# A change to a kernel

A Trainium2 kernel in Tile for eight cores. Each change is traced through the code before it is run; then its result is given, and at the end why.

## The inputs

From the reference program:

~~~python
D_MODEL = 1024
BATCH = 1
SEQ = 1024
DEPTH = 1
MIX_WIDTH = D_MODEL
ATT_WIDTH = MIX_WIDTH // 2
GMLP_WIDTH = MIX_WIDTH - ATT_WIDTH
ATT_HEAD_DIM = 64
N_ATT_HEADS = ATT_WIDTH // ATT_HEAD_DIM
N_GMLP_GROUPS = 8
GMLP_GROUP_DIM = GMLP_WIDTH // N_GMLP_GROUPS
CHUNK = 128
Q_BLOCK = 128
D_FF = 2816
CONV_WIDTH = 3
EPS = 1e-6
Q_END = ATT_WIDTH
K_END = 2 * ATT_WIDTH
V_END = 3 * ATT_WIDTH
U_END = V_END + GMLP_WIDTH
G_END = U_END + GMLP_WIDTH
IN_COLS = G_END + N_ATT_HEADS
kernel_name = "fox_gmlp_convffn_hybrid"
_drawn_inputs = setup_float32
def setup_float32(seed: int = 0) -> dict:
    key = jax.random.key(0)
    ks = jax.random.split(key, 16)
    f32 = jnp.float32
    x = jax.random.normal(ks[0], (BATCH, SEQ, D_MODEL), f32)
    norm_mix_g = 1.0 + 0.02 * jax.random.normal(ks[1], (DEPTH, D_MODEL), f32)
    w_in = jax.random.normal(ks[2], (DEPTH, D_MODEL, IN_COLS), f32) * D_MODEL ** -0.5
    b_forget = 2.0 + 0.5 * jax.random.normal(ks[3], (DEPTH, N_ATT_HEADS), f32)
    gmlp_norm_g = 1.0 + 0.02 * jax.random.normal(ks[4], (DEPTH, GMLP_WIDTH), f32)
    w_spatial = jax.random.normal(ks[5], (DEPTH, N_GMLP_GROUPS, CHUNK, CHUNK), f32) * CHUNK ** -0.5
    b_spatial = 1.0 + 0.1 * jax.random.normal(ks[6], (DEPTH, N_GMLP_GROUPS, CHUNK), f32)
    w_out = jax.random.normal(ks[7], (DEPTH, MIX_WIDTH, D_MODEL), f32) * MIX_WIDTH ** -0.5
    norm_ffn_g = 1.0 + 0.02 * jax.random.normal(ks[8], (DEPTH, D_MODEL), f32)
    w_up = jax.random.normal(ks[9], (DEPTH, D_MODEL, 2 * D_FF), f32) * D_MODEL ** -0.5
    conv_w = jax.random.normal(ks[10], (DEPTH, CONV_WIDTH, 2 * D_FF), f32) * CONV_WIDTH ** -0.5
    conv_b = 0.01 * jax.random.normal(ks[11], (DEPTH, 2 * D_FF), f32)
    w_down = jax.random.normal(ks[12], (DEPTH, D_FF, D_MODEL), f32) * D_FF ** -0.5
    norm_final_g = 1.0 + 0.02 * jax.random.normal(ks[13], (D_MODEL,), f32)
    return {"x": x, "norm_mix_g": norm_mix_g, "w_in": w_in, "b_forget": b_forget,
            "gmlp_norm_g": gmlp_norm_g, "w_spatial": w_spatial, "b_spatial": b_spatial,
            "w_out": w_out, "norm_ffn_g": norm_ffn_g, "w_up": w_up, "conv_w": conv_w,
            "conv_b": conv_b, "w_down": w_down, "norm_final_g": norm_final_g}
def setup_float32(seed=0):
    import zlib
    import numpy as np
    out = dict(_drawn_inputs(seed))
    spreads = {}
    factors = {'norm_mix_g': 3.543,
     'gmlp_norm_g': 8.0,
     'norm_ffn_g': 4.552,
     'conv_b': 22.153,
     'norm_final_g': 7.537}
    for name, (base, spread) in spreads.items():
        noise = np.random.default_rng([zlib.crc32(name.encode()), seed]).standard_normal(out[name].shape)
        drawn = base * np.exp(spread * noise) if base else spread * noise
        out[name] = __import__('jax').numpy.asarray(drawn.astype(out[name].dtype))
    for name, factor in factors.items():
        out[name] = (out[name] * factor).astype(out[name].dtype)
    return out
def setup_inputs():
    return {k: jnp.asarray(v).astype(jnp.bfloat16) for k, v in setup_float32(0).items()}
~~~

## The kernel

This version passes the check below.

~~~python
import concourse.bass as bass
from concourse import mybir
from concourse.libnrt import PhysicalAddress
from concourse.replica_groups import get_dma_mask_from_physical, logical_to_physical_core_id
from concourse.kernels.custom_comms.mesh import tile_mesh_allgather_device, tile_mesh_alltoall_device
AF = mybir.ActivationFunctionType
ALU = mybir.AluOpType
AX = mybir.AxisListType
BF = mybir.dt.bfloat16
F32 = mybir.dt.float32
G8 = [list(range(8))]
EPS = 1e-6
NEG = -1.0e30
def input_shard_spec():
    eight = ("core_a", "core_b", "hbm")
    return {
        "w_spatial": (None, eight, None, None),
        "b_spatial": (None, eight, None),
        "gmlp_norm_g": (None, eight),
        "b_forget": (None, eight),
    }
def kernel(tc, ins, outs):
    nc = tc.nc
    out = outs[0][0]
    x = ins["x"][0]
    w_in = ins["w_in"][0]
    w_out = ins["w_out"][0]
    w_up = ins["w_up"][0]
    w_down = ins["w_down"][0]
    with tc.sbuf_pool(name="sb", bufs=1) as sb, tc.sbuf_pool(name="wk", bufs=2) as wk, tc.psum_pool(
        name="pp", bufs=8
    ) as pp:
        TAGS = {"ps": 5, "nat": 2, "po": 1}
        def ps(dt=F32, shape=(128, 512), tag="ps"):
            return pp.tile(list(shape), dt, tag=tag, name=tag, bufs=TAGS[tag])
        identf = sb.tile([128, 128], F32, name="identf")
        ident = sb.tile([128, 128], BF, name="ident")
        triu = sb.tile([128, 128], F32, name="triu")
        onesf = sb.tile([128, 128], F32, name="onesf")
        onesb = sb.tile([1, 128], BF, name="onesb")
        maskq = sb.tile([128, 128], BF, name="maskq")
        pairs = sb.tile([128, 128], F32, name="pairs")
        epst = sb.tile([128, 1], F32, name="epst")
        zb = sb.tile([128, 512], BF, name="zb")
        w_in_sb = sb.tile([128, 8, 321], BF, name="w_in_sb", tag="early0")
        w_out_sb = sb.tile([128, 8, 1024], BF, name="w_out_sb")
        w_up_sb = sb.tile([128, 8, 704], BF, name="w_up_sb")
        w_dn_sb = [sb.tile([128, 3, 1024], BF, name=f"wd{r}") for r in range(6)] + [None, None]
        xt = sb.tile([128, 4, 1024], BF, name="xt", tag="early1")
        xr = [sb.tile([128, 512], BF, name=f"xr{h}") for h in range(2)]
        rows = sb.tile([17, 128], BF, name="rows")
        prow = sb.tile([1, 1024 + 65], BF, name="prow")
        cw = sb.tile([4, 704], BF, name="cw")
        wsp = sb.tile([128, 128], BF, name="wsp")
        gate = sb.tile([1, 8], BF, name="gate")
        nc.scalar.preload_act_table_set("natural_log_exp_and_others")
        nc.sync.dma_start(out=xt[:, 0, :], in_=x[0:128, :])
        nc.sync.dma_start(out=xt[:, 1, :], in_=x[128:256, :])
        nc.sync.dma_start(out=rows[0:8, :], in_=ins["norm_mix_g"][0].rearrange("(t p) -> t p", p=128))
        nc.sync.dma_start(out=xt[:, 2, :], in_=x[256:384, :])
        nc.sync.dma_start(out=rows[8:16, :], in_=ins["norm_ffn_g"][0].rearrange("(t p) -> t p", p=128))
        nc.sync.dma_start(out=rows[16:17, :], in_=ins["b_spatial"][0])
        nc.sync.dma_start(out=xt[:, 3, :], in_=x[384:512, :])
        pid = nc.sync.partition_id()
        nc.vector.memset(zb[:], 0.0)
        nc.vector.memset(identf[:], 0.0)
        nc.vector.memset(onesf[:], 1.0)
        nc.vector.memset(onesb[:], 1.0)
        nc.vector.memset(epst[:], EPS)
        nc.gpsimd.affine_select(out=identf[:], in_=identf[:], compare_op=ALU.not_equal, fill=1.0, base=0,
                                pattern=[[-1, 128]], channel_multiplier=1)
        nc.vector.tensor_copy(ident[:], identf[:])
        nc.gpsimd.affine_select(out=maskq[:], in_=zb[:, 0:128], compare_op=ALU.is_ge, fill=NEG, base=0,
                                pattern=[[-1, 128]], channel_multiplier=1)
        nc.gpsimd.affine_select(out=triu[:], in_=onesf[:], compare_op=ALU.is_ge, fill=0.0, base=0,
                                pattern=[[1, 128]], channel_multiplier=-1)
        nc.vector.tensor_copy(pairs[:], identf[:])
        nc.vector.tensor_copy(pairs[0:64, 64:128], identf[0:64, 0:64])
        nc.vector.tensor_copy(pairs[64:128, 0:64], identf[64:128, 64:128])
        def load_xr(h):
            for c in range(2):
                nc.sync.dma_start(out=xr[h][c * 64:(c + 1) * 64, :],
                                  in_=x[bass.ds(pid * 64 + h * 512, 64), c * 512:(c + 1) * 512])
        w_in_v = w_in.rearrange("(t p) c -> p t c", p=128)
        def load_w_in():
            nc.sync.dma_start(out=w_in_sb[:, :, 320:321], in_=w_in_v[:, :, bass.ds(pid + 2560, 1)])
            for dst, src in ((128, 1536), (192, 2048), (256, 1024), (0, 0), (64, 512)):
                nc.sync.dma_start(out=w_in_sb[:, :, dst:dst + 64], in_=w_in_v[:, :, bass.ds(pid * 64 + src, 64)])
        nc.gpsimd.dma_start(out=prow[:, 0:64], in_=ins["gmlp_norm_g"][:, :])
        nc.gpsimd.dma_start(out=prow[:, 64:65], in_=ins["b_forget"][:, :])
        nc.gpsimd.dma_start(out=wsp[:], in_=ins["w_spatial"][0, 0])
        nc.gpsimd.dma_start(out=prow[:, 65:65 + 1024], in_=ins["norm_final_g"][:].unsqueeze(0))
        def load_cw():
            for a in range(2):
                nc.sync.dma_start(out=cw[0:3, a * 352:(a + 1) * 352],
                                  in_=ins["conv_w"][0][:, bass.ds(pid * 352 + a * 2816, 352)])
                nc.sync.dma_start(out=cw[3:4, a * 352:(a + 1) * 352],
                                  in_=ins["conv_b"][0:1, bass.ds(pid * 352 + a * 2816, 352)])
        def load_w_out():
            for r in range(0, 8, 4):
                for a in range(2):
                    w_o = w_out[a * 512 + r * 64:a * 512 + r * 64 + 256, :].rearrange("(r p) n -> p r n", p=64)
                    nc.sync.dma_start(out=w_out_sb[a * 64:(a + 1) * 64, r:r + 4], in_=w_o)
        def load_w_up():
            w_up_v = w_up.rearrange("(t p) c -> p t c", p=128)
            for a in range(2):
                nc.sync.dma_start(out=w_up_sb[:, :, a * 352:(a + 1) * 352],
                                  in_=w_up_v[:, :, bass.ds(pid * 352 + a * 2816, 352)])
        def load_w_dn(r0, r1):
            for r in range(r0, r1):
                if r >= 6:
                    w_dn_sb[r] = sb.tile([128, 3, 1024], BF, name=f"wd{r}", tag=f"early{r - 6}")
                nc.sync.dma_start(out=w_dn_sb[r][:, 0:2, :],
                                  in_=w_down[r * 352:r * 352 + 256, :].rearrange("(t p) n -> p t n", p=128))
                nc.sync.dma_start(out=w_dn_sb[r][0:96, 2, :], in_=w_down[r * 352 + 256:r * 352 + 352, :])
        def hold(i, ap):
            nc.sync.dma_start(out=gate[:, i:i + 1], in_=ap)
        par = sb.tile([128, 17], F32, name="par")
        bc65 = sb.tile([128, 65], F32, name="bc65")
        wsT = sb.tile([128, 128], BF, name="wsT")
        def params0():
            p0 = ps()
            nc.tensor.matmul(p0[:, 0:17], lhsT=rows[:], rhs=ident[0:17, 0:17], start=True, stop=True)
            nc.vector.tensor_copy(par[:], p0[:, 0:17])
        def params1():
            p1 = ps()
            nc.tensor.matmul(p1[:, 0:65], lhsT=onesb[:], rhs=prow[:, 0:65], start=True, stop=True)
            nc.vector.tensor_copy(bc65[:], p1[:, 0:65])
            p2 = ps(BF, (128, 1024))
            nc.tensor.transpose(p2[:, 0:128], wsp[:], ident[:])
            nc.vector.tensor_tensor(wsT[:], p2[:, 0:128], triu[:], ALU.mult)
        qa = sb.tile([66, 1024], BF, name="qa")
        ka = sb.tile([66, 1024], BF, name="ka")
        vaug = sb.tile([128, 8, 65], BF, name="vaug")
        uv = sb.tile([128, 8, 128], BF, name="uv")
        z = sb.tile([128, 8], F32, name="z")
        nlf = sb.tile([128, 8], F32, name="nlf")
        pref = sb.tile([128, 9], F32, name="pref")
        chl = sb.tile([128, 8, 2], BF, name="chl")
        mixN = [sb.tile([128, 4, 128], BF, name=f"mixN{h}") for h in range(2)]
        mixT = [sb.tile([128, 512], BF, name=f"mixT{h}") for h in range(2)]
        mixr = [sb.tile([128, 8, 64], BF, name=f"mixr{h}") for h in range(2)]
        h2 = [sb.tile([128, 512], F32, name=f"h2_{h}") for h in range(2)]
        hs0 = [sb.tile([128, 512], BF, name=f"hs0_{h}") for h in range(2)]
        hs = [sb.tile([128, 512], BF, name=f"hsend{h}") for h in range(2)]
        xT = [sb.tile([128, 8, 512], BF, name=f"xT{h}", tag=f"xT{h}") for h in range(2)]
        hr = [sb.tile([128, 8, 512], BF, name=f"hrecv{h}") for h in range(2)]
        hc = sb.tile([128, 6, 2 + 1024], BF, name="hc")
        acts = [sb.tile([128, 3, 512], BF, name=f"acts{h}") for h in range(2)]
        actr = [sb.tile([128, 8, 3, 64], BF, name=f"actr{h}") for h in range(2)]
        osend = [sb.tile([128, 512], BF, name=f"os{h}") for h in range(2)]
        cwT = sb.tile([128, 6, 4], F32, name="cwT")
        gfin = sb.tile([128, 512], F32, name="gfin")
        def fills():
            nc.vector.memset(pref[:, 0:1], 0.0)
            nc.gpsimd.memset(qa[64:66, :], 1.0)
            nc.gpsimd.memset(vaug[:, :, 64:65], 1.0)
            nc.gpsimd.memset(hc[:, :, 0:2], 0.0)
            for h in range(2):
                nc.gpsimd.memset(acts[h][96:128, 2, :], 0.0)
        def rsqrt_mean(dst, src, dim):
            nc.scalar.activation(dst, src, AF.Ln, scale=1.0 / dim, bias=epst[:])
            nc.scalar.activation(dst, dst, AF.Exp, scale=-0.5)
        def sumsq(src):
            junk = wk.tile([128, 512], BF, name="junk2", tag="junk2")
            s1 = wk.tile([128, 1], F32, name="s1", tag="s1")
            nc.scalar.activation(junk[:], src, AF.Square, accum_out=s1[:])
            return s1
        def row_rstd(s1, pr=None):
            p = ps()
            nc.tensor.matmul(p[:, 0:1], lhsT=(pairs if pr is None else pr)[:], rhs=s1[:], start=True, stop=True)
            s3 = wk.tile([128, 1], F32, name="s3", tag="s3")
            rsqrt_mean(s3[:], p[:, 0:1], 1024.0)
            return s3
        nts = {}
        def nt_hn(key, src, s3):
            nts[key] = wk.tile([128, 512], BF, name="hn", tag="hn")
            nc.vector.tensor_scalar(nts[key][:], src, s3[:], None, ALU.mult)
        def nt_tr(key):
            tp = ps(BF, (128, 4, 2, 64))
            for d in range(4):
                nc.tensor.transpose(tp[:, d], nts[key][:, d * 128:(d + 1) * 128], ident[:])
            nts[key] = tp
        def nt_ev(key, gain, dst):
            nc.vector.tensor_tensor(dst.rearrange("p (c d f) -> p d c f", c=2, d=4), nts[key][:],
                                    gain.rearrange("p (c d) -> p d c", c=2).unsqueeze(3).to_broadcast(
                                        [128, 4, 2, 64]), ALU.mult)
        def gather(dst, src):
            tile_mesh_allgather_device(tc, dst, src, "R p f -> S p R f", replica_groups=G8)
        xs = {}
        def x_sq(t):
            junk = wk.tile([128, 1024], BF, name="junk4", tag="junk4", bufs=1)
            s1 = wk.tile([128, 1], F32, name="s1x", tag="s1x", bufs=4)
            s3 = wk.tile([128, 1], F32, name="s3x", tag="s3x", bufs=4)
            nc.scalar.activation(junk[:], xt[:, t, :], AF.Square, accum_out=s1[:])
            rsqrt_mean(s3[:], s1[:], 1024.0)
            xs[t] = s3
        def x_hn(t):
            hn = wk.tile([128, 1024], BF, name="hn4", tag="pt", bufs=3)
            nc.vector.tensor_scalar(hn[:], xt[:, t, :], xs[t][:], None, ALU.mult)
            xs[t] = hn
        def x_tr(t):
            tp = ps(BF, (128, 8, 128))
            for k in range(8):
                nc.tensor.transpose(tp[:, k], xs[t][:, k * 128:(k + 1) * 128], ident[:])
            xs[t] = tp
        def x_ev(t):
            nc.vector.tensor_tensor(xT[0][:, :, t * 128:(t + 1) * 128], xs[t][:],
                                    par[:, 0:8].unsqueeze(2).to_broadcast([128, 8, 128]), ALU.mult)
        def stage0_send(h):
            nt_ev("x", par[:, 0:8], hs0[h][:])
            tile_mesh_allgather_device(tc, xT[h][:].rearrange("p k (r f) -> p k r f", r=8),
                                       hs0[h][:].rearrange("p (k f) -> p k f", k=8), "R p k f -> S p k R f",
                                       replica_groups=G8)
        def warm(n, src):
            p = ps()
            for i in range(n):
                nc.tensor.matmul(p[:], lhsT=ident[:], rhs=src, start=(i == 0), stop=(i == n - 1))
        pns = {}
        def nat(h, t):
            if t % 2 == 0:
                pns[h, t // 2] = ps(F32, (128, 2, 193), "nat")
            pn = pns[h, t // 2]
            for kt in range(8):
                nc.tensor.matmul(pn[:, t % 2, :], lhsT=xT[h][:, kt, t * 128:(t + 1) * 128],
                                 rhs=w_in_sb[:, kt, 128:321], start=(kt == 0), stop=(kt == 7))
        def zadd(h, tt):
            T = 4 * h + 2 * tt
            nc.vector.tensor_scalar(z[:, T:T + 2], pns[h, tt][:, :, 192], bc65[:, 64:65], None, ALU.add)
        def vcopy(h):
            for tt in range(2):
                T = 4 * h + 2 * tt
                nc.vector.tensor_copy(vaug[:, T:T + 2, 0:64], pns[h, tt][:, :, 128:192])
        def gelu(h, tt):
            T = 4 * h + 2 * tt
            nc.scalar.activation(uv[:, T:T + 2, :], pns[h, tt][:, :, 0:128], AF.Gelu_apprx_tanh)
        def qk(h, k0, k1):
            if k0 == 0:
                pns[h, "q"] = ps()
            for kt in range(k0, k1):
                nc.tensor.matmul(pns[h, "q"][:], lhsT=w_in_sb[:, kt, 0:128], rhs=xT[h][:, kt, :],
                                 start=(kt == 0), stop=(kt == 7))
        def qk_out(h):
            cols = slice(h * 512, h * 512 + 512)
            pq = pns[h, "q"]
            nc.scalar.mul(qa[0:64, cols], pq[0:64, :], 0.125)
            nc.scalar.copy(ka[0:64, cols], pq[64:128, :])
        def forget1(h):
            t4 = slice(4 * h, 4 * h + 4)
            ab = wk.tile([128, 4], F32, name="ab", tag="ab")
            ex = wk.tile([128, 4], F32, name="ex", tag="ex")
            ln = wk.tile([128, 4], F32, name="ln", tag="ln")
            mn = wk.tile([128, 4], F32, name="mn", tag="mn")
            nc.vector.tensor_scalar(mn[:], z[:, t4], 0.0, None, ALU.min)
            nc.vector.scalar_tensor_tensor(ab[:], mn[:], 2.0, z[:, t4], ALU.mult, ALU.subtract)
            nc.scalar.activation(ex[:], ab[:], AF.Exp)
            nc.scalar.activation(ln[:], ex[:], AF.Ln, bias=1.0)
            pns[h, "f"] = (ln, mn)
        def forget2(h):
            t4 = slice(4 * h, 4 * h + 4)
            ln, mn = pns[h, "f"]
            nc.vector.tensor_tensor(nlf[:, t4], ln[:], mn[:], ALU.subtract)
            nc.vector.tensor_tensor_scan(pref[:, 4 * h + 1:4 * h + 5], onesf[:, 0:4], nlf[:, t4],
                                         pref[:, 4 * h:4 * h + 1], ALU.mult, ALU.add)
            pc = ps()
            nc.tensor.matmul(pc[:, 0:4], lhsT=triu[:], rhs=nlf[:, t4], start=True, stop=False)
            nc.tensor.matmul(pc[:, 0:4], lhsT=onesf[:], rhs=pref[:, t4], start=False, stop=True)
            nc.vector.tensor_copy(chl[:, t4, 0], pc[:, 0:4])
            nc.vector.tensor_tensor(chl[:, t4, 1], pc[:, 0:4], chl[:, t4, 0], ALU.subtract)
        def crow(h):
            pr = ps()
            for t in range(4):
                nc.tensor.matmul(pr[64:66, t * 128:(t + 1) * 128], lhsT=chl[:, 4 * h + t, :], rhs=ident[:],
                                 start=True, stop=True)
            nc.vector.tensor_copy(ka[64:66, h * 512:h * 512 + 512], pr[64:66, :])
        vns = [None, None]
        def gmlp1a_v(h):
            t4 = slice(4 * h, 4 * h + 4)
            sq = wk.tile([128, 4, 64], F32, name="sq", tag="sq")
            nc.vector.tensor_tensor(sq[:], uv[:, t4, 64:128], uv[:, t4, 64:128], ALU.mult)
            sg_ss = wk.tile([128, 4], F32, name="sg_ss", tag="sg_ss")
            nc.vector.reduce_sum(sg_ss[:], sq[:], axis=AX.X)
            pns[h, "ss"] = sg_ss
            vg = wk.tile([128, 4, 64], F32, name="vg", tag="vg")
            nc.vector.tensor_tensor(vg[:], uv[:, t4, 64:128], bc65[:, 0:64].unsqueeze(1).to_broadcast([128, 4, 64]),
                                    ALU.mult)
            pns[h, "vg"] = vg
        def gmlp1a_s(h):
            rs = wk.tile([128, 4], F32, name="sg_rs", tag="sg_rs")
            rsqrt_mean(rs[:], pns[h, "ss"][:], 64.0)
            pns[h, "rs"] = rs
        def gmlp1b(h):
            vns[h] = wk.tile([128, 4, 64], BF, name="vn", tag="vn")
            nc.vector.tensor_tensor(vns[h][:], pns[h, "vg"][:],
                                    pns[h, "rs"][:].unsqueeze(2).to_broadcast([128, 4, 64]), ALU.mult)
        def gmlp2(h):
            t4 = slice(4 * h, 4 * h + 4)
            pm = ps(F32, (128, 4, 64))
            nc.tensor.matmul(pm[:], lhsT=wsT[:], rhs=vns[h][:], start=True, stop=True)
            nc.vector.scalar_tensor_tensor(mixN[h][:, :, 64:128], pm[:], par[:, 16:17], uv[:, t4, 0:64], ALU.add,
                                           ALU.mult)
        pts, ptTs, pos = {}, {}, [None, None]
        def att_s(h, i):
            T = 4 * h + i
            parts = []
            for c in range(h + 1):
                w = 512 if c < h else (i + 1) * 128
                p = ps()
                nc.tensor.matmul(p[:, 0:w], lhsT=qa[:, T * 128:T * 128 + 128], rhs=ka[:, c * 512:c * 512 + w],
                                 start=True, stop=(c < h))
                if c == h:
                    nc.tensor.matmul(p[:, w - 128:w], lhsT=ident[:], rhs=maskq[:], start=False, stop=True)
                parts.append((p, c, w))
            pts[h, i] = parts
        def att_m(h, i):
            mx = wk.tile([128, 2], F32, name="mx", tag="mx", bufs=4)
            for p, c, w in pts[h, i]:
                nc.vector.reduce_max(mx[:, c:c + 1], p[:, 0:w], axis=AX.X, negate=True)
            if h:
                nc.vector.tensor_tensor(mx[:, 0:1], mx[:, 0:1], mx[:, 1:2], ALU.min)
            pts[h, i, "m"] = mx
        def att_e(h, i):
            pt = wk.tile([128, 1024], BF, name="pt", tag="pt", bufs=3)
            for p, c, w in pts[h, i]:
                nc.scalar.activation(pt[:, c * 512:c * 512 + w], p[:, 0:w], AF.Exp, bias=pts[h, i, "m"][:, 0:1])
            pts[h, i] = pt
        def att_t(h, i):
            n = 4 * h + i + 1
            tp = ps(BF, (128, 1024))
            for j in range(n):
                nc.tensor.transpose(tp[:, j * 128:(j + 1) * 128], pts[h, i][:, j * 128:(j + 1) * 128], ident[:])
            pts[h, i] = tp
        def att_c(h, i):
            n = 4 * h + i + 1
            pT = wk.tile([128, 1024], BF, name="ptT", tag="ptT", bufs=3)
            nc.vector.tensor_copy(pT[:, 0:n * 128], pts[h, i][:, 0:n * 128])
            ptTs[h, i] = pT
        def att_v(h, i):
            n = 4 * h + i + 1
            if i == 0:
                pos[h] = ps(F32, (128, 4, 65), "po")
            for j in range(n):
                nc.tensor.matmul(pos[h][:, i, :], lhsT=ptTs[h, i][:, j * 128:(j + 1) * 128], rhs=vaug[:, j, :],
                                 start=(j == 0), stop=(j == n - 1))
        def finish_mix(h):
            rec = wk.tile([128, 4], F32, name="rec", tag="rec")
            nc.vector.reciprocal(rec[:], pos[h][:, :, 64])
            nc.vector.tensor_tensor(mixN[h][:, :, 0:64], pos[h][:, :, 0:64],
                                    rec[:].unsqueeze(2).to_broadcast([128, 4, 64]), ALU.mult)
            tp = ps(BF, (128, 4, 128))
            for t in range(4):
                nc.tensor.transpose(tp[:, t, :], mixN[h][:, t, :], ident[:])
            nc.vector.tensor_copy(mixT[h][:].rearrange("p (a b) -> p a b", a=4), tp[:])
        def exchange1(h):
            tile_mesh_alltoall_device(tc, mixr[h][:], mixT[h][:].rearrange("p (s f) -> p s f", s=8),
                                      "R p S f -> S p R f", replica_groups=G8)
        s1s, s3s = [None, None], [None, None]
        def stage3_mm(h):
            p = ps()
            for r in range(8):
                for c in range(2):
                    nc.tensor.matmul(p[c * 64:(c + 1) * 64, :], lhsT=mixr[h][:, r, :],
                                     rhs=w_out_sb[:, r, c * 512:(c + 1) * 512], start=(r == 0), stop=(r == 7))
            s1s[h] = p
        def stage3_add(h):
            nc.vector.tensor_tensor(h2[h][:], s1s[h][:], xr[h][:], ALU.add)
            s1s[h] = sumsq(h2[h][:])
        def stage3_rs(h):
            s3s[h] = row_rstd(s1s[h])
        def stage3_hn(h):
            nt_hn(h, h2[h][:], s3s[h])
        def stage3_send(h):
            nt_ev(h, par[:, 8:16], hs[h][:])
            gather(hr[h][:], hs[h][:])
        def conv_params():
            pw = ps()
            for ct in range(6):
                n = 96 if ct % 3 == 2 else 128
                c0 = (ct // 3) * 352 + (ct % 3) * 128
                nc.tensor.matmul(pw[0:n, ct * 4:ct * 4 + 4], lhsT=cw[:, c0:c0 + n], rhs=ident[0:4, 0:4], start=True,
                                 stop=True)
            for a in range(2):
                nc.vector.tensor_copy(cwT[:, a * 3:a * 3 + 2, :].rearrange("p a b -> p (a b)"),
                                      pw[:, a * 12:a * 12 + 8])
                nc.vector.tensor_copy(cwT[0:96, a * 3 + 2, :], pw[0:96, a * 12 + 8:a * 12 + 12])
            pg = ps()
            for c in range(2):
                nc.tensor.matmul(pg[c * 64:(c + 1) * 64, :], lhsT=onesb[:, 0:64],
                                 rhs=prow[:, 65 + c * 512:65 + (c + 1) * 512], start=True, stop=True)
            nc.scalar.copy(gfin[:], pg[:])
        ys = {}
        ups = {}
        def up_mm(h, ft, a, k0=0, k1=8):
            n = 96 if ft == 2 else 128
            c0 = a * 352 + ft * 128
            if k0 == 0:
                ups[h, ft, a] = ps()
            for kt in range(k0, k1):
                nc.tensor.matmul(ups[h, ft, a][0:n, :], lhsT=w_up_sb[:, kt, c0:c0 + n],
                                 rhs=hr[h][:, :, kt * 64:(kt + 1) * 64], start=(kt == 0), stop=(kt == 7))
        def up_post(h, ft, a):
            b = 2 + h * 512
            n = 96 if ft == 2 else 128
            ct = a * 3 + ft
            p = ups[h, ft, a]
            nc.scalar.copy(hc[0:n, ct, b:b + 512], p[0:n, :])
            y0 = wk.tile([128, 512], BF, name="y0", tag="y0")
            y1 = wk.tile([128, 512], BF, name="y1", tag="y1")
            y2 = wk.tile([128, 512], BF, name="y2", tag="y2")
            nc.scalar.activation(y0[0:n], p[0:n, :], AF.Identity, scale=cwT[0:n, ct, 2:3], bias=cwT[0:n, ct, 3:4])
            nc.vector.scalar_tensor_tensor(y1[0:n], hc[0:n, ct, b - 1:b + 511], cwT[0:n, ct, 1:2], y0[0:n],
                                           ALU.mult, ALU.add)
            nc.vector.scalar_tensor_tensor(y2[0:n], hc[0:n, ct, b - 2:b + 510], cwT[0:n, ct, 0:1], y1[0:n],
                                           ALU.mult, ALU.add)
            ys[a] = y2
        def up(h, ft, a):
            up_mm(h, ft, a)
            up_post(h, ft, a)
        def glu(h, ft):
            n = 96 if ft == 2 else 128
            sl = wk.tile([128, 512], BF, name="sl", tag="sl")
            nc.scalar.activation(sl[0:n], ys[1][0:n], AF.Silu)
            nc.vector.tensor_tensor(acts[h][0:n, ft, :], sl[0:n], ys[0][0:n], ALU.mult)
        def stage4(h):
            for ft in range(3):
                up(h, ft, 1)
                up(h, ft, 0)
                glu(h, ft)
        def exchange3(h):
            tile_mesh_alltoall_device(tc, actr[h][:], acts[h][:].rearrange("p t (s f) -> p t s f", s=8),
                                      "R p t S f -> S p R t f", replica_groups=G8)
        def norm_out(p, res, n, dst, pr):
            h3 = wk.tile([128, 512], F32, name="h3", tag="h3")
            nc.vector.tensor_tensor(h3[:, 0:n], p, res, ALU.add)
            junk = wk.tile([128, 512], BF, name="junk2", tag="junk2")
            s1 = wk.tile([128, 1], F32, name="s1", tag="s1")
            nc.scalar.activation(junk[:, 0:n], h3[:, 0:n], AF.Square, accum_out=s1[:])
            s3 = row_rstd(s1, pr)
            return h3, s3
        def stage5(h):
            p = ps()
            for r in range(8):
                for t in range(3):
                    n = 96 if t == 2 else 128
                    for c in range(2):
                        nc.tensor.matmul(p[c * 64:(c + 1) * 64, :], lhsT=actr[h][0:n, r, t, :],
                                         rhs=w_dn_sb[r][0:n, t, c * 512:(c + 1) * 512], start=(r == 0 and t == 0),
                                         stop=(r == 7 and t == 2))
            h3, s3 = norm_out(p[:], h2[h][:], 512, None, pairs)
            nc.vector.scalar_tensor_tensor(osend[h][:], h3[:], s3[:], gfin[:], ALU.mult, ALU.mult)
        def send_root(cc, h):
            for arm in tc.SwitchCoreId([mybir.EngineType.Pool]):
                rank = arm.logical % 8
                root = PhysicalAddress.from_phys(
                    logical_to_physical_core_id(arm.logical - rank, arm.node_id_4), node_id=arm.node_id_4)
                cc.remote_dma(hr[h][:, rank, :], osend[h][:], remote_sem=cc.sems[h], pid=root.pnc,
                              routing_id=root.rid,
                              dma_engine_mask=get_dma_mask_from_physical(arm.pa.phys, root.phys))
                if rank == 0:
                    cc.wait_inc(cc.sems[h], 96, acquire=[hr[h][:]])
        def send_all(cc, h):
            inc = cc.remote_dma_broadcast_einops(hr[h][:], osend[h][:], remote_sem=cc.sems[h],
                                                 repeat="R p f -> S p R f")
            cc.wait_inc(cc.sems[h], inc, acquire=[hr[h][:]])
        def store(h):
            for c in range(2):
                o = out[h * 512:(h + 1) * 512, c * 512:(c + 1) * 512].rearrange("(r p) n -> p r n", p=64)
                nc.sync.dma_start(out=o, in_=hr[h][c * 64:(c + 1) * 64])
        E = mybir.EngineType
        with tc.manual_schedule(engines={E.PE, E.Activation, E.DVE, E.SP}):
            fills()
            warm(3, zb[:])
            x_sq(0)
            x_sq(1)
            x_hn(0)
            params0()
            x_tr(0)
            load_xr(1)
            load_w_in()
            x_sq(2)
            x_hn(1)
            x_tr(1)
            x_ev(0)
            x_sq(3)
            x_hn(2)
            x_tr(2)
            x_ev(1)
            xr1s = sumsq(xr[1][:])
            x_hn(3)
            x_tr(3)
            x_ev(2)
            xr1s = row_rstd(xr1s)
            warm(2, zb[:])
            nt_hn("x", xr[1][:], xr1s)
            x_ev(3)
            nt_tr("x")
            nat(0, 0)
            stage0_send(1)
            params1()
            nat(0, 1)
            load_xr(0)
            load_cw()
            hold(0, xT[1][0:1, 0, 0:1])
            load_w_out()
            nat(0, 2)
            zadd(0, 0)
            nat(0, 3)
            zadd(0, 1)
            forget1(0)
            qk(0, 0, 5)
            forget2(0)
            qk(0, 5, 8)
            gelu(0, 0)
            gelu(0, 1)
            vcopy(0)
            qk_out(0)
            nc.scalar.preload_act_table_set("natural_log_exp_and_others")
            crow(0)
            gmlp1a_v(0)
            nat(1, 0)
            att_s(0, 0)
            att_s(0, 1)
            att_m(0, 0)
            att_e(0, 0)
            att_s(0, 2)
            att_m(0, 1)
            att_e(0, 1)
            att_s(0, 3)
            nat(1, 1)
            att_m(0, 2)
            att_e(0, 2)
            att_t(0, 0)
            att_m(0, 3)
            att_e(0, 3)
            gmlp1a_s(0)
            att_c(0, 0)
            nat(1, 2)
            att_t(0, 1)
            att_c(0, 1)
            att_v(0, 0)
            att_t(0, 2)
            att_c(0, 2)
            att_v(0, 1)
            att_t(0, 3)
            att_c(0, 3)
            att_v(0, 2)
            gmlp1b(0)
            att_v(0, 3)
            gmlp2(0)
            zadd(1, 0)
            nat(1, 3)
            finish_mix(0)
            exchange1(0)
            hold(2, mixr[0][0:1, 0, 0:1])
            load_w_up()
            load_w_dn(0, 1)
            zadd(1, 1)
            forget1(1)
            qk(1, 0, 5)
            forget2(1)
            qk(1, 5, 8)
            gelu(1, 0)
            gelu(1, 1)
            vcopy(1)
            qk_out(1)
            nc.scalar.preload_act_table_set("natural_log_exp_and_others")
            crow(1)
            gmlp1a_v(1)
            gmlp1a_s(1)
            stage3_mm(0)
            gmlp1b(1)
            stage3_add(0)
            att_s(1, 0)
            att_m(1, 0)
            att_s(1, 1)
            stage3_rs(0)
            att_e(1, 0)
            gmlp2(1)
            stage3_hn(0)
            nt_tr(0)
            att_m(1, 1)
            stage3_send(0)
            att_e(1, 1)
            att_t(1, 0)
            att_s(1, 2)
            att_c(1, 0)
            att_m(1, 2)
            att_e(1, 2)
            att_t(1, 1)
            att_c(1, 1)
            att_v(1, 0)
            att_s(1, 3)
            att_m(1, 3)
            att_e(1, 3)
            att_t(1, 2)
            att_c(1, 2)
            att_v(1, 1)
            conv_params()
            att_v(1, 2)
            att_t(1, 3)
            att_c(1, 3)
            up_mm(0, 0, 1, 0, 4)
            att_v(1, 3)
            up_mm(0, 0, 1, 4, 8)
            finish_mix(1)
            exchange1(1)
            hold(4, hr[0][0:1, 0, 0:1])
            load_w_dn(1, 3)
            hold(3, mixr[1][0:1, 0, 0:1])
            load_w_dn(3, 4)
            up_post(0, 0, 1)
            up_mm(0, 0, 0)
            stage3_mm(1)
            stage3_add(1)
            up_mm(0, 1, 1, 0, 6)
            stage3_rs(1)
            up_mm(0, 1, 1, 6, 8)
            stage3_hn(1)
            up_mm(0, 1, 0, 0, 4)
            nt_tr(1)
            stage3_send(1)
            up_mm(0, 1, 0, 4, 8)
            up_post(0, 0, 0)
            glu(0, 0)
            up_post(0, 1, 1)
            up_post(0, 1, 0)
            glu(0, 1)
            up(0, 2, 1)
            up(0, 2, 0)
            glu(0, 2)
            exchange3(0)
            hold(5, hr[1][0:1, 0, 0:1])
            load_w_dn(4, 8)
            stage4(1)
            exchange3(1)
            nc.scalar.preload_act_table_set("natural_log_exp_and_others")
            with tc.collective(replica_groups=G8, shared_outs=[hr[0][:], hr[1][:]], sems=2) as cc:
                stage5(0)
                send_root(cc, 0)
                store(0)
                stage5(1)
                send_all(cc, 1)
                store(1)
~~~

## The check

Each version is built for the chip and then run in the instruction-level simulator with its race detector on. The run must end, and the outputs must be finite and agree with the reference within bounds. A version can fail by a data race, a semaphore race, a deadlock, NaN or inf, wrong values, a read of memory that it has not written, or a refusal by the build. The simulator fills memory that was never written with NaN and refuses most reads of bytes that still belong to an earlier tile. Tile gives a tile its slot at its first write; tiles of one tag take their slots in the order in which the code first writes them, while other ready work may be reordered; a deadlock over slots is found when the kernel is built. The race detector takes semaphore waits and drains, with what follows from them, as order. Queue order serves between TensorE's matmuls and transposes, except in the row-tile case below; on another engine it does not order a compute instruction's write after an earlier compute instruction's read, whatever the distance. It also counts as data races, when nothing orders them, two engines on one PSUM bank and 32-partition quadrant, reads included; two matmuls from different row tiles of one tiling mode into one bank and quadrant; and two Pool instructions in which different Q7 cores both read or both write the same 16 partitions, the cores being counted from each operand's start partition. A wait on an engine's compute instruction covers its earlier compute instructions. Most reads of SBUF or PSUM bytes last written under another tensor's name are refused, padding included.

## Change 1, to the kernel above

~~~diff
--- before.py
+++ after.py
@@ -27,10 +27,11 @@
     w_out = ins["w_out"][0]
     w_up = ins["w_up"][0]
     w_down = ins["w_down"][0]
+    E = mybir.EngineType
     with tc.sbuf_pool(name="sb", bufs=1) as sb, tc.sbuf_pool(name="wk", bufs=2) as wk, tc.psum_pool(
         name="pp", bufs=8
-    ) as pp:
-        TAGS = {"ps": 5, "nat": 2, "po": 1}
+    ) as pp, tc.manual_schedule(engines={E.PE, E.Activation, E.DVE, E.SP}):
+        TAGS = {"ps": 4, "nat": 3, "po": 1}
         def ps(dt=F32, shape=(128, 512), tag="ps"):
             return pp.tile(list(shape), dt, tag=tag, name=tag, bufs=TAGS[tag])
         identf = sb.tile([128, 128], F32, name="identf")
@@ -167,7 +168,7 @@
             nc.scalar.activation(junk[:], src, AF.Square, accum_out=s1[:])
             return s1
         def row_rstd(s1, pr=None):
-            p = ps()
+            p = ps(tag="nat")
             nc.tensor.matmul(p[:, 0:1], lhsT=(pairs if pr is None else pr)[:], rhs=s1[:], start=True, stop=True)
             s3 = wk.tile([128, 1], F32, name="s3", tag="s3")
             rsqrt_mean(s3[:], p[:, 0:1], 1024.0)
@@ -177,7 +178,7 @@
             nts[key] = wk.tile([128, 512], BF, name="hn", tag="hn")
             nc.vector.tensor_scalar(nts[key][:], src, s3[:], None, ALU.mult)
         def nt_tr(key):
-            tp = ps(BF, (128, 4, 2, 64))
+            tp = ps(BF, (128, 4, 2, 64), "nat")
             for d in range(4):
                 nc.tensor.transpose(tp[:, d], nts[key][:, d * 128:(d + 1) * 128], ident[:])
             nts[key] = tp
@@ -240,11 +241,18 @@
             for kt in range(k0, k1):
                 nc.tensor.matmul(pns[h, "q"][:], lhsT=w_in_sb[:, kt, 0:128], rhs=xT[h][:, kt, :],
                                  start=(kt == 0), stop=(kt == 7))
-        def qk_out(h):
+        def qk_out(h, i):
             cols = slice(h * 512, h * 512 + 512)
             pq = pns[h, "q"]
-            nc.scalar.mul(qa[0:64, cols], pq[0:64, :], 0.125)
-            nc.scalar.copy(ka[0:64, cols], pq[64:128, :])
+            if i == 0:
+                if h:
+                    nc.scalar.mul(qa[0:64, cols], pq[0:64, :], 0.125)
+                else:
+                    nc.vector.tensor_scalar(qa[0:64, cols], pq[0:64, :], 0.125, None, ALU.mult)
+            elif h:
+                nc.scalar.copy(ka[0:64, cols], pq[64:128, :])
+            else:
+                nc.vector.tensor_copy(ka[0:64, cols], pq[64:128, :])
         def forget1(h):
             t4 = slice(4 * h, 4 * h + 4)
             ab = wk.tile([128, 4], F32, name="ab", tag="ab")
@@ -295,7 +303,7 @@
                                     pns[h, "rs"][:].unsqueeze(2).to_broadcast([128, 4, 64]), ALU.mult)
         def gmlp2(h):
             t4 = slice(4 * h, 4 * h + 4)
-            pm = ps(F32, (128, 4, 64))
+            pm = ps(F32, (128, 4, 64), "nat")
             nc.tensor.matmul(pm[:], lhsT=wsT[:], rhs=vns[h][:], start=True, stop=True)
             nc.vector.scalar_tensor_tensor(mixN[h][:, :, 64:128], pm[:], par[:, 16:17], uv[:, t4, 0:64], ALU.add,
                                            ALU.mult)
@@ -326,14 +334,17 @@
             pts[h, i] = pt
         def att_t(h, i):
             n = 4 * h + i + 1
-            tp = ps(BF, (128, 1024))
+            tp = ps(BF, (128, 1024), "nat" if h else "ps")
             for j in range(n):
                 nc.tensor.transpose(tp[:, j * 128:(j + 1) * 128], pts[h, i][:, j * 128:(j + 1) * 128], ident[:])
             pts[h, i] = tp
         def att_c(h, i):
             n = 4 * h + i + 1
             pT = wk.tile([128, 1024], BF, name="ptT", tag="ptT", bufs=3)
-            nc.vector.tensor_copy(pT[:, 0:n * 128], pts[h, i][:, 0:n * 128])
+            if h and i < 2:
+                nc.scalar.copy(pT[:, 0:n * 128], pts[h, i][:, 0:n * 128])
+            else:
+                nc.vector.tensor_copy(pT[:, 0:n * 128], pts[h, i][:, 0:n * 128])
             ptTs[h, i] = pT
         def att_v(h, i):
             n = 4 * h + i + 1
@@ -355,13 +366,14 @@
             tile_mesh_alltoall_device(tc, mixr[h][:], mixT[h][:].rearrange("p (s f) -> p s f", s=8),
                                       "R p S f -> S p R f", replica_groups=G8)
         s1s, s3s = [None, None], [None, None]
-        def stage3_mm(h):
-            p = ps()
-            for r in range(8):
+        def stage3_mm(h, r0=0, r1=8):
+            if r0 == 0:
+                s1s[h] = ps()
+            p = s1s[h]
+            for r in range(r0, r1):
                 for c in range(2):
                     nc.tensor.matmul(p[c * 64:(c + 1) * 64, :], lhsT=mixr[h][:, r, :],
                                      rhs=w_out_sb[:, r, c * 512:(c + 1) * 512], start=(r == 0), stop=(r == 7))
-            s1s[h] = p
         def stage3_add(h):
             nc.vector.tensor_tensor(h2[h][:], s1s[h][:], xr[h][:], ALU.add)
             s1s[h] = sumsq(h2[h][:])
@@ -466,178 +478,178 @@
             for c in range(2):
                 o = out[h * 512:(h + 1) * 512, c * 512:(c + 1) * 512].rearrange("(r p) n -> p r n", p=64)
                 nc.sync.dma_start(out=o, in_=hr[h][c * 64:(c + 1) * 64])
-        E = mybir.EngineType
-        with tc.manual_schedule(engines={E.PE, E.Activation, E.DVE, E.SP}):
-            fills()
-            warm(3, zb[:])
-            x_sq(0)
-            x_sq(1)
-            x_hn(0)
-            params0()
-            x_tr(0)
-            load_xr(1)
-            load_w_in()
-            x_sq(2)
-            x_hn(1)
-            x_tr(1)
-            x_ev(0)
-            x_sq(3)
-            x_hn(2)
-            x_tr(2)
-            x_ev(1)
-            xr1s = sumsq(xr[1][:])
-            x_hn(3)
-            x_tr(3)
-            x_ev(2)
-            xr1s = row_rstd(xr1s)
-            warm(2, zb[:])
-            nt_hn("x", xr[1][:], xr1s)
-            x_ev(3)
-            nt_tr("x")
-            nat(0, 0)
-            stage0_send(1)
-            params1()
-            nat(0, 1)
-            load_xr(0)
-            load_cw()
-            hold(0, xT[1][0:1, 0, 0:1])
-            load_w_out()
-            nat(0, 2)
-            zadd(0, 0)
-            nat(0, 3)
-            zadd(0, 1)
-            forget1(0)
-            qk(0, 0, 5)
-            forget2(0)
-            qk(0, 5, 8)
-            gelu(0, 0)
-            gelu(0, 1)
-            vcopy(0)
-            qk_out(0)
-            nc.scalar.preload_act_table_set("natural_log_exp_and_others")
-            crow(0)
-            gmlp1a_v(0)
-            nat(1, 0)
-            att_s(0, 0)
-            att_s(0, 1)
-            att_m(0, 0)
-            att_e(0, 0)
-            att_s(0, 2)
-            att_m(0, 1)
-            att_e(0, 1)
-            att_s(0, 3)
-            nat(1, 1)
-            att_m(0, 2)
-            att_e(0, 2)
-            att_t(0, 0)
-            att_m(0, 3)
-            att_e(0, 3)
-            gmlp1a_s(0)
-            att_c(0, 0)
-            nat(1, 2)
-            att_t(0, 1)
-            att_c(0, 1)
-            att_v(0, 0)
-            att_t(0, 2)
-            att_c(0, 2)
-            att_v(0, 1)
-            att_t(0, 3)
-            att_c(0, 3)
-            att_v(0, 2)
-            gmlp1b(0)
-            att_v(0, 3)
-            gmlp2(0)
-            zadd(1, 0)
-            nat(1, 3)
-            finish_mix(0)
-            exchange1(0)
-            hold(2, mixr[0][0:1, 0, 0:1])
-            load_w_up()
-            load_w_dn(0, 1)
-            zadd(1, 1)
-            forget1(1)
-            qk(1, 0, 5)
-            forget2(1)
-            qk(1, 5, 8)
-            gelu(1, 0)
-            gelu(1, 1)
-            vcopy(1)
-            qk_out(1)
-            nc.scalar.preload_act_table_set("natural_log_exp_and_others")
-            crow(1)
-            gmlp1a_v(1)
-            gmlp1a_s(1)
-            stage3_mm(0)
-            gmlp1b(1)
-            stage3_add(0)
-            att_s(1, 0)
-            att_m(1, 0)
-            att_s(1, 1)
-            stage3_rs(0)
-            att_e(1, 0)
-            gmlp2(1)
-            stage3_hn(0)
-            nt_tr(0)
-            att_m(1, 1)
-            stage3_send(0)
-            att_e(1, 1)
-            att_t(1, 0)
-            att_s(1, 2)
-            att_c(1, 0)
-            att_m(1, 2)
-            att_e(1, 2)
-            att_t(1, 1)
-            att_c(1, 1)
-            att_v(1, 0)
-            att_s(1, 3)
-            att_m(1, 3)
-            att_e(1, 3)
-            att_t(1, 2)
-            att_c(1, 2)
-            att_v(1, 1)
-            conv_params()
-            att_v(1, 2)
-            att_t(1, 3)
-            att_c(1, 3)
-            up_mm(0, 0, 1, 0, 4)
-            att_v(1, 3)
-            up_mm(0, 0, 1, 4, 8)
-            finish_mix(1)
-            exchange1(1)
-            hold(4, hr[0][0:1, 0, 0:1])
-            load_w_dn(1, 3)
-            hold(3, mixr[1][0:1, 0, 0:1])
-            load_w_dn(3, 4)
-            up_post(0, 0, 1)
-            up_mm(0, 0, 0)
-            stage3_mm(1)
-            stage3_add(1)
-            up_mm(0, 1, 1, 0, 6)
-            stage3_rs(1)
-            up_mm(0, 1, 1, 6, 8)
-            stage3_hn(1)
-            up_mm(0, 1, 0, 0, 4)
-            nt_tr(1)
-            stage3_send(1)
-            up_mm(0, 1, 0, 4, 8)
-            up_post(0, 0, 0)
-            glu(0, 0)
-            up_post(0, 1, 1)
-            up_post(0, 1, 0)
-            glu(0, 1)
-            up(0, 2, 1)
-            up(0, 2, 0)
-            glu(0, 2)
-            exchange3(0)
-            hold(5, hr[1][0:1, 0, 0:1])
-            load_w_dn(4, 8)
-            stage4(1)
-            exchange3(1)
-            nc.scalar.preload_act_table_set("natural_log_exp_and_others")
-            with tc.collective(replica_groups=G8, shared_outs=[hr[0][:], hr[1][:]], sems=2) as cc:
-                stage5(0)
-                send_root(cc, 0)
-                store(0)
-                stage5(1)
-                send_all(cc, 1)
-                store(1)
+        fills()
+        warm(4, zb[:])
+        x_sq(0)
+        x_sq(1)
+        params0()
+        x_hn(0)
+        x_tr(0)
+        load_xr(1)
+        load_w_in()
+        x_sq(2)
+        x_hn(1)
+        x_tr(1)
+        x_ev(0)
+        x_sq(3)
+        x_hn(2)
+        x_tr(2)
+        x_ev(1)
+        warm(2, zb[:])
+        xr1s = sumsq(xr[1][:])
+        x_hn(3)
+        x_tr(3)
+        x_ev(2)
+        xr1s = row_rstd(xr1s)
+        nat(0, 0)
+        x_ev(3)
+        nt_hn("x", xr[1][:], xr1s)
+        nat(0, 1)
+        nt_tr("x")
+        stage0_send(1)
+        nat(0, 2)
+        params1()
+        load_xr(0)
+        load_cw()
+        hold(0, xT[1][0:1, 0, 0:1])
+        load_w_out()
+        nat(0, 3)
+        zadd(0, 0)
+        zadd(0, 1)
+        forget1(0)
+        qk(0, 0, 8)
+        qk_out(0, 0)
+        forget2(0)
+        gelu(0, 0)
+        gelu(0, 1)
+        nc.scalar.preload_act_table_set("natural_log_exp_and_others")
+        qk_out(0, 1)
+        crow(0)
+        vcopy(0)
+        gmlp1a_v(0)
+        att_s(0, 0)
+        att_s(0, 1)
+        att_m(0, 0)
+        att_e(0, 0)
+        att_s(0, 2)
+        att_m(0, 1)
+        att_e(0, 1)
+        att_s(0, 3)
+        nat(1, 0)
+        att_m(0, 2)
+        att_e(0, 2)
+        att_t(0, 0)
+        att_m(0, 3)
+        att_e(0, 3)
+        gmlp1a_s(0)
+        att_c(0, 0)
+        nat(1, 1)
+        att_t(0, 1)
+        att_c(0, 1)
+        att_v(0, 0)
+        att_t(0, 2)
+        att_c(0, 2)
+        att_v(0, 1)
+        nat(1, 2)
+        att_t(0, 3)
+        att_c(0, 3)
+        att_v(0, 2)
+        gmlp1b(0)
+        att_v(0, 3)
+        gmlp2(0)
+        nat(1, 3)
+        finish_mix(0)
+        exchange1(0)
+        hold(2, mixr[0][0:1, 0, 0:1])
+        load_w_up()
+        load_w_dn(0, 1)
+        zadd(1, 0)
+        zadd(1, 1)
+        qk(1, 0, 8)
+        gelu(1, 0)
+        gelu(1, 1)
+        vcopy(1)
+        nc.scalar.preload_act_table_set("natural_log_exp_and_others")
+        forget1(1)
+        qk_out(1, 0)
+        qk_out(1, 1)
+        gmlp1a_v(1)
+        stage3_mm(0, 0, 3)
+        forget2(1)
+        stage3_mm(0, 3, 6)
+        crow(1)
+        stage3_mm(0, 6, 8)
+        gmlp1a_s(1)
+        stage3_add(0)
+        att_s(1, 0)
+        att_m(1, 0)
+        att_s(1, 1)
+        stage3_rs(0)
+        att_e(1, 0)
+        stage3_hn(0)
+        nt_tr(0)
+        att_m(1, 1)
+        stage3_send(0)
+        att_e(1, 1)
+        gmlp1b(1)
+        att_t(1, 0)
+        gmlp2(1)
+        att_s(1, 2)
+        att_c(1, 0)
+        att_m(1, 2)
+        att_e(1, 2)
+        att_t(1, 1)
+        att_c(1, 1)
+        att_v(1, 0)
+        att_s(1, 3)
+        att_m(1, 3)
+        att_e(1, 3)
+        att_t(1, 2)
+        att_c(1, 2)
+        att_v(1, 1)
+        conv_params()
+        att_v(1, 2)
+        att_t(1, 3)
+        att_c(1, 3)
+        up_mm(0, 0, 1, 0, 4)
+        att_v(1, 3)
+        up_mm(0, 0, 1, 4, 8)
+        finish_mix(1)
+        exchange1(1)
+        hold(4, hr[0][0:1, 0, 0:1])
+        load_w_dn(1, 3)
+        hold(3, mixr[1][0:1, 0, 0:1])
+        load_w_dn(3, 4)
+        up_post(0, 0, 1)
+        up_mm(0, 0, 0)
+        stage3_mm(1)
+        stage3_add(1)
+        up_mm(0, 1, 1, 0, 6)
+        stage3_rs(1)
+        up_mm(0, 1, 1, 6, 8)
+        stage3_hn(1)
+        up_mm(0, 1, 0, 0, 4)
+        nt_tr(1)
+        stage3_send(1)
+        up_mm(0, 1, 0, 4, 8)
+        up_post(0, 0, 0)
+        glu(0, 0)
+        up_post(0, 1, 1)
+        up_post(0, 1, 0)
+        glu(0, 1)
+        up(0, 2, 1)
+        up(0, 2, 0)
+        glu(0, 2)
+        exchange3(0)
+        hold(5, hr[1][0:1, 0, 0:1])
+        load_w_dn(4, 8)
+        stage4(1)
+        exchange3(1)
+        nc.scalar.preload_act_table_set("natural_log_exp_and_others")
+        with tc.collective(replica_groups=G8, shared_outs=[hr[0][:], hr[1][:]], sems=2) as cc:
+            stage5(0)
+            send_root(cc, 0)
+            store(0)
+            stage5(1)
+            send_all(cc, 1)
+            store(1)
~~~

### Trace

1. The hunks, in order.
 - `E` moves up, and `tc.manual_schedule(...)` now encloses the whole body, set-up code included.
 - `TAGS` becomes `{"ps": 4, "nat": 3, "po": 1}`, eight banks in all.
 - `row_rstd`, `nt_tr`, `gmlp2` and `att_t` for h=1 take their PSUM tile from "nat".
 - `qk_out` is split by `i`; for h=0 it runs on VectorE.
 - `att_c` for (1,0) and (1,1) uses `nc.scalar.copy`.
 - `stage3_mm` takes an `r` range and keeps its tile in `s1s[h]`.
 - The body is dedented and reordered, among others `params0`, `warm`, `nat`, `qk`, `qk_out`, `forget1/2`, `crow`, `vcopy`, `gmlp1b/2`, `stage3_mm`, `zadd`, and the table preload after each gelu pair.

2. Set-up inside the manual region: can an engine block itself?
 - VectorE runs the five memsets, then `tensor_copy(ident)`, which waits for Pool's `affine_select` of `identf`. That select waits only for the earlier memset of `identf`.
 - `maskq` and `triu` need `zb` and `onesf`, both memset before the VectorE wait.
 - SP issues `xt`, `rows` and `partition_id`, then `load_xr(1)`, in the same order as their uses.
 - `params0` now precedes `x_hn(0)`. It needs `rows` and `ident`, both issued earlier, and `par` is written before `x_ev(0)`. There is no cycle.

3. "ps" with four slots, first part.
 - The order is warm, p0, x0, x1, x2, warm, x3, p1, p2, q0, pc, pr.
 - The x2 tile needs one free slot. The warm tile has no reader, and p0 is freed by the copy to `par`, which stands before `x_hn(0)` on VectorE.
 - x3 and p1 need at most the slots freed by `x_ev(0)` and `x_ev(1)`, which wait only on transposes already issued.
 - q0 lives until `qk_out(0, 1)`. pc and pr are freed by VectorE copies. TensorE issues `qk`, pc, pr; VectorE issues `qk_out(0,0)`, the scan, the chl copies, `qk_out(0,1)`, the crow copy. Each waits backwards only.

4. "nat" with three slots, first half.
 - N1 is `row_rstd`, N2 `nat(0,0)`, N3 `nt_tr("x")`, N4 `nat(0,2)`.
 - N4 needs N1, which is freed by the Ln on ScalarE; that follows `sumsq` and the pairs matmul, both earlier.
 - N2 and N4 are freed by `zadd`, `gelu` and `vcopy(0)`; N3 by `nt_ev`.
 - `nat(1,0)` and `nat(1,2)` then take N5 and N6, and `gmlp2(0)` N7. That is exactly three, and N7 is read by VectorE before `finish_mix(0)`. N2 to N4 all have their last readers before `att_m(0,0)`, so this holds.

5. Attention for h=0.
 - s00 to s03 fill the four slots. t00 needs one, and `att_e(0,0)` frees s00 after `att_m(0,0)`.
 - `att_e(0,3)` needs a fourth "pt" slot of three, so it waits for t00 on TensorE. t00 waits for e0 and for `nat(1,0)`, which depends on the gather from `hs0[1]`, sent earlier. No path leads back to e3.
 - c03 needs ptT of (0,0), freed by `att_v(0,0)`, which TensorE issues before t03.

6. The h=1 middle, the tightest place.
 - Live "ps" tiles are q1, the stage3 tile, pc and pr: four.
 - `att_s(1,0)` takes two at once. q1 is freed by both ScalarE `qk_out(1, ·)` calls, which follow only `forget1(1)`; pc and pr are freed by VectorE copies before `stage3_add(0)`.
 - `att_s(1,1)` takes the other two, needing `stage3_add(0)`, whose matmuls are all earlier on TensorE.
 - All four slots now hold scores. `stage3_rs(0)` would stall on "ps" if it used that tag, as `att_e(1,0)` follows it on ScalarE. It uses "nat", and N5 to N7 are freed by then. The question closes at `p = ps(tag="nat")`.

7. "nat" from there: rs, nt_tr(0), t10, gmlp2(1), t11, t12, t13.
 - gmlp2(1) needs the rs slot, freed by Ln before `att_e(1,0)`.
 - t11 needs nt_tr(0)'s slot, freed by `nt_ev` in `stage3_send(0)`.
 - t12 needs gmlp2(1)'s or t10's. The first is read by VectorE before `att_m(1,2)`; the second by the ScalarE copy after e11.
 - ScalarE order is e10, e11, c10, e12, c11, e13. c10 needs t10, which needs e10. e12 needs s12, issued after gmlp2 on TensorE, whose `vn` comes from VectorE after `nt_ev`. c11 needs t11, issued after s12. e13 needs s13, issued after `att_v(1,0)`, which needs c10. The chain runs forward.

8. The feed-forward part with four "ps" slots.
 - After `up_post(0,0,1)`: u(0,0,0), stage3(1) and u(0,1,1) are asked for, and u(0,1,0) is the fourth.
 - `stage3_rs(1)` and `nt_tr(1)` use "nat", so no fifth is asked for before `up_post(0,0,0)`.
 - `conv_params` plus u(0,0,1) plus the finish_mix tile is also four, with pw freed by VectorE and pg by ScalarE.

9. Interleaved accumulation: does a start in pc or pr disturb the `stage3_mm(0, ...)` sums? In the Trainium skill, "PSUM — Partial Sum Buffer", a first matmul clears bits only over its own bank and quadrants. pc and pr are separate live tiles in separate banks, and `start=(r == 0)` still occurs once per half. The two `nat` groups of a tile also run one after the other.

10. New operands.
 - `tensor_copy(ka[0:64, cols], pq[64:128, :])` reads one fp32 PSUM input and writes bf16 SBUF, 64 partitions at starts 64 and 0. By the Trainium skill, "VectorE: DVE Perf Modes", a changed start quadrant makes an instruction held; the hang needs two SBUF tensor inputs, absent here.
 - `nc.scalar.copy` from a bf16 PSUM tile is an allowed read at element alignment. It reads `0:n*128`, and transposes j=0 to n-1 wrote all of it.
 - The factor 0.125 is exact on either engine.

11. Do producers precede moved reads?
 - `forget1(1)` follows both `zadd(1, ·)`; `gmlp1a_v(1)` follows gelu; `gmlp2(1)` follows `gmlp1b(1)`; `att_v(1,0)` follows `vcopy(1)`; `mixN[1]` is complete before `finish_mix(1)`.
 - `bc65` is written in `params1`, before `zadd(0,0)`.
 - Activation tables: `forget1(1)` now comes after the preload that follows gelu, so Exp and Ln have their set.
 - ScalarE and VectorE both read the `nat`, `q` and score banks. Tile's bank-level tracking orders them within a tile.

12. Weighing. No cycle over slots, no unwritten read and no illegal operand was found. The riskiest access is the two-tile `att_s(1,1)` with all four "ps" slots in use ahead of `stage3_rs(0)`; the move of `row_rstd` to "nat" closes it. The forecast is a pass, with a slot deadlock as the remaining risk.

Verdict before the run: it passes the check (chance of passing: 87 in 100).

### Result

The version passed the check.

## Why change 1 passed

A near version deadlocked:

~~~text
concourse.bass_interp.DeadlockException: Deadlock detected!
Tile ps_619 (needed by I-620, InstMatmult from kernel.py::172) is waiting for a slot of tag 'ps' (without tag= or offset=, a tile's tag is its name) of pool 'pp' (bufs=4); all of that tag's slots are held by ps_605, ps_607, ps_614, ps_616.
If the tiles on a line above must be live at the same time, raise bufs= for their tag or give some of them another tag.
Core 0, ins I-622, InstActivation from kernel.py::163 deadlocked waiting for instruction I-620, InstMatmult from kernel.py::172 to complete in instruction I-622
[cut]
~~~

From that version to this one:

~~~diff
--- before.py
+++ after.py
@@ -169,5 +169,5 @@
             return s1
         def row_rstd(s1, pr=None):
-            p = ps()
+            p = ps(tag="nat")
             nc.tensor.matmul(p[:, 0:1], lhsT=(pairs if pr is None else pr)[:], rhs=s1[:], start=True, stop=True)
             s3 = wk.tile([128, 1], F32, name="s3", tag="s3")
@@ -179,5 +179,5 @@
             nc.vector.tensor_scalar(nts[key][:], src, s3[:], None, ALU.mult)
         def nt_tr(key):
-            tp = ps(BF, (128, 4, 2, 64))
+            tp = ps(BF, (128, 4, 2, 64), "nat")
             for d in range(4):
                 nc.tensor.transpose(tp[:, d], nts[key][:, d * 128:(d + 1) * 128], ident[:])
@@ -304,5 +304,5 @@
         def gmlp2(h):
             t4 = slice(4 * h, 4 * h + 4)
-            pm = ps(F32, (128, 4, 64))
+            pm = ps(F32, (128, 4, 64), "nat")
             nc.tensor.matmul(pm[:], lhsT=wsT[:], rhs=vns[h][:], start=True, stop=True)
             nc.vector.scalar_tensor_tensor(mixN[h][:, :, 64:128], pm[:], par[:, 16:17], uv[:, t4, 0:64], ALU.add,
~~~

The place most likely to break is `stage3_rs(0)`. In this order it stands after `att_s(1, 0)` and `att_s(1, 1)`, each of which takes two "ps" tiles (`for c in range(h + 1)`). With `"ps": 4`, those scores fill the tag. `att_e(1, 0)` is the first reader that can release any of them, and on ScalarE it is issued behind the Ln of `row_rstd`. `p = ps(tag="nat")` gives `row_rstd` a bank of the other tag, where the earlier tiles are already released, so Ln can run.

The near version had `p = ps()` there. Its message names two links of the cycle: `ps_619`, needed by matmul I-620, waits on `ps_605, ps_607, ps_614, ps_616`, and I-622, an activation, waits for I-620. The pairs 605/607 and 614/616 are the two score pairs: numbering the tiles and instructions that `att_s`, `att_m` and `att_s` make from 605 puts the score tiles at 605, 607, 614 and 616 and the tile of `row_rstd` at 619, and no other `row_rstd` call has this spacing before it. The code closes the cycle: freeing a slot needs the exponential of `att_e(1, 0)`, which stands behind I-622 on ScalarE.

The rule comes from the message and the code: a tile waits while all its tag's slots are held, and an engine in a manual schedule keeps its written order. In the earlier kernel the same call order was safe because `"ps": 5` left a fifth slot. The `row_rstd` line is the one the message ties to; that it alone would suffice is not run.

On a chip. No chip run of this version is shown, and a pass in the simulator leaves that open.

The trace in hindsight. Step 6 decided it, predicting the near version's stall exactly.

Step 3 is false in "wait only on transposes already issued": `x_ev` also reads `par[:, 0:8]`, written by the VectorE copy in `params0`.

Step 6 is false in "which follow only forget1(1)": on ScalarE two gelu calls and the table preload also come earlier.

Step 11 is false in "both read the `nat`, `q` and score banks": q0 is read by VectorE only and q1 by ScalarE only.

Step 11 is also false in "`mixN[1]` is complete before `finish_mix(1)`": `gmlp2(1)` writes only columns 64:128, and `finish_mix(1)` itself writes 0:64, ahead of its transposes.

Step 2 is false in "in the same order as their uses": SP loads `xt[:, 2, :]` before `rows[8:16, :]` and `rows[16:17, :]`, while `params0`, which reads all of `rows`, stands before `x_sq(2)`.

None changes the finding. The pass settles the slot doubts of steps 3 to 8 for this order and, in the simulator only, the operands of step 10. No step rested on left-out lines.

To carry over. When a PSUM tag loses a slot in a manually ordered kernel, count the live tiles at each new request and check that the reader freeing one is not issued, on its engine, behind a consumer of that request.
